# A change to a kernel

A Trainium2 kernel in Tile. Each change is traced through the code before it is run; then its result is given, and at the end why.

## The inputs

From the reference program:

~~~python
D_MODEL = 1024
BATCH = 1
SEQ = 2048
DEPTH = 1
DEC_BATCH = 1
DEC_SEQ = 64
PAST_LEN = 1024
CHUNK = 64
D_MIX = D_MODEL
HEAD_DIM = 64
D_ATTN = D_MIX // 2
D_CMLP = D_MIX - D_ATTN
N_HEADS = D_ATTN // HEAD_DIM
N_KV_HEADS = 2
GQA_GROUP = N_HEADS // N_KV_HEADS
D_KV = N_KV_HEADS * HEAD_DIM
WINDOW = 128
N_PREV_CHUNKS = WINDOW // CHUNK
ROPE_DIM = HEAD_DIM // 4
ROPE_THETA = 500000.0
CMLP_BLOCK = 128
CMLP_GROUP_DIM = 64
CMLP_GROUPS = D_CMLP // CMLP_GROUP_DIM
D_IN = D_ATTN + 2 * D_KV + 2 * D_CMLP
D_FF = ((-(-8 * D_MODEL // 3) + 255) // 256) * 256
ALPHA = (2 * DEPTH) ** 0.25
BETA = (8 * DEPTH) ** -0.25
LN_EPS = 1e-5
NEG_INF = -1e30
kernel_name = "hybrid_swa_sink_chunk_gmlp_stream_step"
_first_inputs = setup_inputs
_narrow_inputs = setup_inputs
~~~

## The kernel

This version passes the check below. Parts that the changes do not touch are left out, as marked.

~~~python
from contextlib import ExitStack
import concourse.bass as bass
import concourse.tile as tile
from concourse import mybir
from concourse._compat import with_exitstack
from concourse.masks import make_identity
F32 = mybir.dt.float32
F32R = mybir.dt.float32r
AF = mybir.ActivationFunctionType
ALU = mybir.AluOpType
AX = mybir.AxisListType
PSUM = bass.MemoryType.PSUM
DRAM = bass.MemoryType.DRAM
P = 128
D = 1024
KD = D // P
NP = 16
NT = 17
SEQ = 2048
DEC = 64
TOK = SEQ + DEC
DFF = 2816
NFF = DFF // P
ALPHA = 2.0 ** 0.25
# ... lines 25 to 33 stand in the diff
def hybrid_step(ctx: ExitStack, tc: tile.TileContext, x_prompt, x_sample, xT_prompt, xT_sample, cache_kT, cache_v, w_in,
                ln_v_g, ln_v_b, sinks, w_spatialT, vecs, w_out, w_gate_up, w_down, ln2_g, ln2_b, rope,
                y_prompt, y_sample, wk_p, wv_p, nk_s, nv_s, nvm_s):
    nc = tc.nc
    ctx.enter_context(tc.manual_schedule())
    x_prompt, x_sample = x_prompt[0], x_sample[0]
    cache_v = cache_v[0, 0]
    w_in, w_out, w_down = w_in[0], w_out[0], w_down[0]
    y_prompt, y_sample = y_prompt[0], y_sample[0]
    def x_rows(t):
# ... lines 44 to 54 stand in the diff
    nc.gpsimd.memset(neg_half, -0.5)
    ps1 = ctx.enter_context(tc.tile_pool(name="ps1", bufs=2, space=PSUM))
    warm = const.tile([P, 1], F32, name="warm")
    rstd_a = const.tile([P, NT], F32, name="rstd_a")
    vecT = const.tile([P, 32], F32, name="vecT")
    def rstd(out, var, m, pool):
        e = pool.tile([P, 1], F32, name="rs_e", tag="rs_e", bufs=4)
        nc.vector.tensor_scalar(e[:m], var, EPS, None, op0=ALU.add)
        nc.gpsimd.tensor_tensor(out=out, in0=e[:m], in1=neg_half[:m], op=ALU.pow)
    m1 = ExitStack()
    mp = m1.enter_context(tc.tile_pool(name="mp", bufs=2))
    def raw_tile(name):
        return mp.tile([P, 512], F32, name=name, tag="raw", bufs=4)
    PE, PP, PS, VR = 2, 2, 1, 3
    vv_t = {}
    x_t, xT, w_hl = {}, {}, {}
    def load_x(t):
        src = xT_prompt[t] if t < NP else xT_sample
        for h in range(2):
            x_t[t, h] = raw_tile("x").rearrange("p (k q) -> p k q", q=P)[:, :, :rows(t)]
            nc.sync.dma_start(out=x_t[t, h], in_=src[:, 4 * h:4 * h + 4])
    def split(hi, lo, src, on=None):
        nc.scalar.copy(hi, src)
        (on or nc.vector).tensor_tensor(out=lo, in0=src, in1=hi.bitcast(F32), op=ALU.subtract)
    w_raw = {}
    def step(g, k0):
        return 1 if g == "D" or (g == "A" and k0 == 0) else 1024 // GRP[g][1]
    def load_w(g):
        c0, n = GRP[g]
        kk = 2048 // n
        for k0 in range(0, KD, kk):
            st = step(g, k0)
            big = wp.tile([P, kk, n], F32, name=f"w{g}{k0}r", tag="W") if g != "D" else None
            for j in range(0, kk, st):
                raw = raw_tile("wraw").rearrange("p (k c) -> p k c", c=n) if g == "D" else big[:, j:j + st]
                nc.sync.dma_start(
                    out=raw, in_=w_in[(k0 + j) * P:(k0 + j + st) * P, c0:c0 + n].rearrange("(k p) c -> p k c", p=P))
                w_raw[g, k0 + j] = raw
            if g == "D":
                split_w(g, k0)
    def split_w(g, k0):
        n = GRP[g][1]
        kk = 2048 // n
        st = step(g, k0)
        hi = wp.tile([P, kk, n], F32R, name=f"w{g}{k0}h", tag="W")
        lo = wp.tile([P, kk, n], F32R, name=f"w{g}{k0}l", tag="W")
        for j in range(0, kk, st):
            split(hi[:, j:j + st], lo[:, j:j + st], w_raw.pop((g, k0 + j)))
            for i in range(st):
                w_hl[g, k0 + j + i] = (hi[:, j + i], lo[:, j + i])
    def xT_half(t, h):
        m = rows(t)
        hi = mp.tile([P, 4, P], F32R, name="xh", tag="xh", bufs=4)
        lo = mp.tile([P, 4, P], F32R, name="xl", tag="xl", bufs=4)
        split(hi[:, :, :m], lo[:, :, :m], x_t.pop((t, h)), nc.gpsimd if t > 1 else None)
        for j in range(4):
            xT[t, 4 * h + j] = (hi[:, j, :m], lo[:, j, :m])
    def mm3(out, parts):
        n = len(parts)
        for i, ((ah, al), (bh, bl)) in enumerate(parts):
            nc.tensor.matmul(out, ah, bh, start=(i == 0), stop=False)
            nc.tensor.matmul(out, ah, bl, start=False, stop=False)
            nc.tensor.matmul(out, al, bh, start=False, stop=(i == n - 1))
    def proj(t, g):
        n = GRP[g][1]
        pj = ps1.tile([P, 512], F32, name="pj", tag="pj")
        mm3(pj[:rows(t), :n], [(xT[t, k], w_hl[g, k]) for k in range(KD)])
        return pj
    qk_t, vd, uu, vm, kb, qT = {}, {}, {}, {}, {}, {}
    begun = {}
    def go(f, *a):
        g = begun.pop((f, a), None) or f(*a)
        if next(g, "end") is None:
            begun[f, a] = g
    def do_A(t):
        m = rows(t)
        pj = proj(t, "A")
# ... lines 132 to 134 left out
        nc.scalar.copy(qk[:m, 0:512].rearrange("p (j g d) -> p g j d", j=4, g=2),
                       pj[:m].rearrange("p (g j d) -> p g j d", g=2, j=4))
    def split_v(t, src, m):
        v = vd[t] = mp.tile([P, 2, 2, 64], F32R, name="vd", tag="vd", bufs=4)
        split(v[:m, :, 0], v[:m, :, 1], src.rearrange("p (g d) -> p g d", g=2))
# ... lines 140 to 143 left out
    def do_B(t):
        m = rows(t)
        pj = proj(t, "B")
        qk = qk_t[t]
        yield
        nc.scalar.copy(qk[:m, 512:640], pj[:m, 0:128])
        split_v(t, pj[:m, 128:256], m)
# ... lines 151 to 155 left out
        nc.vector.tensor_tensor(out=t1[:m], in0=xr[:, :, 0:16], in1=cs[:, 0:16].unsqueeze(1).to_broadcast([m, 10, 16]), op=ALU.mult)
        nc.vector.tensor_tensor(out=t2[:m, :, 0:8], in0=xr[:, :, 8:16], in1=cs[:, 16:24].unsqueeze(1).to_broadcast([m, 10, 8]), op=ALU.mult)
        nc.vector.tensor_tensor(out=t2[:m, :, 8:16], in0=xr[:, :, 0:8], in1=cs[:, 24:32].unsqueeze(1).to_broadcast([m, 10, 8]), op=ALU.mult)
        nc.vector.tensor_tensor(out=xr[:, :, 0:16], in0=t1[:m], in1=t2[:m], op=ALU.add)
        if t >= NP - 1:
            ko, vo = (wk_p, wv_p) if t < NP else (nk_s, nv_s)
            nc.gpsimd.dma_start(out=ko[0, 0], in_=qk[:m, 512:640].rearrange("p (g d) -> p g d", g=2))
            v = mp.tile([P, 512], F32, name="v", tag="vr", bufs=VR)[:, :P]
            nc.vector.tensor_copy(v[:m], pj[:m, 128:256])
            nc.gpsimd.dma_start(out=vo[0, 0], in_=v[:m].rearrange("p (g d) -> p g d", g=2))
    def qk_T(t):
        m = rows(t)
        qk = qk_t[t]
        pq = ps1.tile([P, 4, P], F32, name="qTp", tag="x", bufs=6)
        for j in range(4):
            nc.tensor.transpose(pq[:, j, :m], qk[:m, j * P:(j + 1) * P], ident[:m, :m])
        pk = ps1.tile([P, P], F32, name="kTp", tag="x", bufs=6)
        nc.tensor.transpose(pk[:, :m], qk[:m, 512:640], ident[:m, :m])
# ... lines 174 to 176 left out
        for g in range(2):
            own, other = slice(64 * g, 64 * g + 64), slice(64 - 64 * g, 128 - 64 * g)
            src = pq[own, :, :m].rearrange("p j (e q) -> p j e q", e=ne)
            hi = q[own, g, :ne].rearrange("p e j q -> p j e q")
            nc.scalar.copy(hi, src)
            nc.vector.tensor_tensor(out=q[other, g, :ne].rearrange("p e j q -> p j e q"), in0=src, in1=hi.bitcast(F32),
                                    op=ALU.subtract)
        yield
        split_k(t, slice(P, P + m), pk[:, :m])
        if t < NP - 1:
            nc.gpsimd.tensor_copy(key_buf(t + 1)[:, :, :, 0:P], key_buf(t)[:, :, :, P:2 * P])
    def split_k(t, cols, src):
        k = key_buf(t)
        for g in range(2):
            own, other = slice(64 * g, 64 * g + 64), slice(64 - 64 * g, 128 - 64 * g)
            nc.scalar.copy(k[own, g, 0, cols], src[own])
            nc.scalar.copy(k[other, g, 0, cols], src[own])
            for half in (own, other):
                nc.vector.tensor_tensor(out=k[half, g, 1, cols], in0=src[own], in1=k[own, g, 0, cols].bitcast(F32), op=ALU.subtract)
    v_t = {}
    def do_C(t):
        m = rows(t)
        pj = proj(t, "C")
# ... lines 200 to 204 left out
        nc.scalar.activation(uu[pr][:m, t % 2], pj[:m], AF.Gelu_apprx_tanh)
    def do_D(t):
        m = rows(t)
        pj = proj(t, "D")
        yield
        v = mp.tile([P, 512], F32, name="vr", tag="vr", bufs=VR)
        nc.scalar.activation(v[:m], pj[:m], AF.Gelu_apprx_tanh)
        v_t[t] = v
    def norm_vm(t):
        m, v = rows(t), v_t.pop(t)
        st = mp.tile([P, 6], F32, name="vst", tag="vst", bufs=2)
        nc.vector.bn_stats(st[:m], v[:m])
        mv = mp.tile([P, 2], F32, name="vmv", tag="vmv", bufs=2)
        nc.vector.bn_aggr(mv[:m], st[:m])
        rs = mp.tile([P, 1], F32, name="vrs", tag="vrs", bufs=2)
        rstd(rs[:m], mv[:m, 1:2], m, mp)
        yield
        nc.vector.tensor_scalar(v[:m], v[:m], mv[:m, 0:1], rs[:m], op0=ALU.subtract, op1=ALU.mult)
        nc.vector.tensor_tensor(out=v[:m], in0=v[:m], in1=lnv_g[:m], op=ALU.mult)
        nc.vector.tensor_tensor(out=vm[t // 2][:m, t % 2], in0=v[:m], in1=lnv_b[:m], op=ALU.add)
        if t == NP:
            nc.gpsimd.dma_start(out=nvm_s[0, 0].rearrange("t g d -> t (g d)"), in_=vm[t // 2][:m, 0])
    def gate(pr, h):
        ts_ = [t for t in (2 * pr, 2 * pr + 1) if t < NT]
        m, n = rows(ts_[0]), len(ts_)
        u, v = uu[pr], vm[pr]
        pg = ps1.tile([P, 4, 2, 64], F32, name="pg", tag="x", bufs=6)
# ... lines 232 to 235 left out
        for j in range(4):
            g = 4 * h + j
            nc.vector.scalar_tensor_tensor(
                out=u[:m, :n, g * 64:(g + 1) * 64], in0=pg[:m, j, :n], scalar=vecT[:m, g:g + 1],
                in1=u[:m, :n, g * 64:(g + 1) * 64], op0=ALU.add, op1=ALU.mult)
    def gate_norm(pr):
        ts_ = [t for t in (2 * pr, 2 * pr + 1) if t < NT]
        m = rows(ts_[0])
        co = co_t[pr] = uu.pop(pr)
        vm.pop(pr)
        for i, t in enumerate(ts_):
            sq = mp.tile([P, 512], F32, name="sq", tag="vr", bufs=VR)
            ss = mp.tile([P, 1], F32, name="css", tag="css", bufs=2)
            nc.scalar.activation(sq[:m], co[:m, i], AF.Square, accum_out=ss[:m])
            nc.vector.tensor_scalar(ss[:m], ss[:m], 1.0 / 512, None, op0=ALU.mult)
            rs = mp.tile([P, 1], F32, name="crs", tag="crs", bufs=2)
            rstd(rs[:m], ss[:m], m, mp)
            nc.vector.tensor_scalar(co[:m, i], co[:m, i], rs[:m], None, op0=ALU.mult)
    def gate_T(t):
        m, i = rows(t), t % 2
        co = co_t[t // 2]
        pc = ps1.tile([P, 4, P], F32, name="pc", tag="x", bufs=6)
        for j in range(4):
            nc.tensor.transpose(pc[:, j, :m], co[:m, i, j * P:(j + 1) * P], ident[:m, :m])
# ... lines 260 to 268 left out
    def attn_S(t, g):
# ... lines 270 to 272 left out
        sl = slice(0, 4) if odd else slice(0, 4, 2)
        ss = {}
        for p in range(2):
            s_ = ss[p] = ps1.tile([P, 384], F32, name="S", tag="x", bufs=6)
# ... lines 277 to 282 left out
        for p in range(2):
            s_ = ss[p]
# ... lines 285 to 298 left out
        for p in range(2):
            for e, sp in enumerate(both):
                i = 2 * p + e
                nc.scalar.activation(pe[:, p, sp[0]:sp[1]], ss[p][:, sp[0]:sp[1]], AF.Exp, scale=0.125,
                                     bias=nm[:, i:i + 1], accum_out=den[:, i:i + 1])
        soft[t, g] = es, den, pe
    def attn_N(t, g):
# ... lines 306 to 308 left out
        sl = slice(0, 4) if odd else slice(0, 4, 2)
# ... lines 310 to 316 left out
    def attn_T(t, g):
# ... lines 318 to 338 left out
        bl = slice(0 if t > 0 else 1, 2 if odd else 1)
        split(hi[:, bl], lo[:, bl], whole[:, bl])
        pT_t[t, g] = hi, lo, st
    def dup_v(t):
        vv = vv_t[t] = mp.tile([P, 2, 2, P], F32R, name="vv", tag="vv", bufs=1)
        for e, v in enumerate((vd[t], vd[t - 1]) if 0 < t < NP else (vd[t],)):
            for half in (slice(0, 64), slice(64, P)):
                nc.gpsimd.tensor_copy(vv[half, e].rearrange("p g d -> p (g d)"),
                                      v[64 * e:64 * e + 64].rearrange("p g s d -> p (g s d)"))
    def attn_PV(t, g):
        hi, lo, st = pT_t.pop((t, g))
        prev = vd[t - 1 if t < NP else "c"] if t > 0 else None
        o_t[t, g] = []
        for e in range(2 if spans(t)[1] else 1):
            o = ps1.tile([P, 2, 2, 64], F32, name=f"o{e}", tag="x", bufs=6)
            o_t[t, g].append(o)
# ... lines 355 to 358 left out
            if not e or t > 0:
                mm.append((vv_t[t][:, e, g], st[:, e]))
            for i, (v, x) in enumerate(mm):
                nc.tensor.matmul(o.rearrange("p a b q -> p (a b q)"), v, x, start=(i == 0), stop=(i == len(mm) - 1))
    def attn_O(t, g):
        os_ = o_t.pop((t, g))
# ... lines 365 to 367 left out
        sq = mp.tile([P, 512], F32, name="osq", tag="vr", bufs=VR)
        for e, o in enumerate(os_):
            rest = sq[0:64, 256 * e:256 * e + 256].rearrange("p (a b q) -> p a b q", a=2, b=2)
            nc.scalar.copy(rest, o[64:P])
            for hh in range(2):
                nc.vector.tensor_tensor(out=ca[64 * hh:64 * hh + 64, 2 * g:2 * g + 2, 64 * e:64 * e + 64],
                                        in0=o[0:64, :, hh], in1=rest[:, :, hh], op=ALU.add)
# ... lines 375 to 377 left out
        m = rows(t)
        sq = sq.rearrange("p (c q) -> p c q", c=4)[:, :, :m]
        nc.scalar.activation(sq, ca[:, :, :m], AF.Square)
        sr = sqr_t[t] = mp.tile([P, P], F32, name="sr", tag="sr", bufs=1)
        nc.vector.tensor_reduce(out=sr[:, :m], in_=sq.rearrange("p c q -> p q c"), op=ALU.add, axis=AX.X)
    def attn_end(t):
        m = rows(t)
        ca = ca_t.pop(t)
        nc.sync.dma_start(out=cat_d[t][:, 0:4, :m], in_=ca[:, :, :m])
        yield
        pr = ps1.tile([P, 2], F32, name="prm", tag="x", bufs=6)
        nc.tensor.matmul(pr[:m], sqr_t.pop(t)[:, :m], rms_w, start=True, stop=True)
# ... lines 390 to 401 left out
    nc.sync.dma_start(out=sk, in_=sinks[0:1, :].to_broadcast([P, 8]))
    rope_sb = mp.tile([P, NT, 32], F32, name="rope_sb", tag="rope", bufs=1)
# ... lines 404 to 406 left out
    load_w("C")
    xT_half(1, 1)
    lnv_g = mp.tile([P, 512], F32, name="lnv_g", tag="lnv_g", bufs=1)
    nc.sync.dma_start(out=lnv_g, in_=ln_v_g[0:1, :].to_broadcast([P, 512]))
# ... lines 411 to 413 left out
    for r in range(2):
        rs_ = slice(64 * r, 64 * r + 64)
        for e in range(2):
            nc.vector.tensor_scalar(nsink[rs_, :, e::2], sk[rs_].rearrange("a (g p r) -> a g p r", g=2, p=2)[:, :, :, r],
                                    -1.0, None, op0=ALU.mult)
    go(do_A, 0)
    go(do_A, 1)
    nc.scalar.copy(warm, neg_half)
    wsT = mp.tile([P, 8, P], F32, name="wsT", tag="wsT", bufs=1)
    nc.sync.dma_start(out=wsT, in_=w_spatialT)
    nc.sync.dma_start(out=vecT, in_=vecs)
    split_w("B", 0)
    go(do_B, 0)
    split_w("C", 0)
    go(do_A, 0)
    go(do_B, 1)
    split_w("C", 4)
# ... lines 431 to 440 left out
    load_w("D")
# ... lines 442 to 469 left out
    nc.sync.dma_start(out=lnv_b, in_=ln_v_b[0:1, :].to_broadcast([P, 512]))
# ... lines 471 to 485 left out
    def cache_tile():
        ck = raw_tile("ck")[:, :P]
        nc.sync.dma_start(out=ck, in_=cache_kT)
        split_k(NP, slice(0, P), ck)
# ... lines 490 to 493 left out
    def load_wo(hf, n):
        for j in range(4):
            raw = raw_tile("woraw")
            nc.sync.dma_start(out=raw, in_=w_out[(4 * hf + j) * P:(4 * hf + j + 1) * P, n * 512:(n + 1) * 512])
            wo_raw[hf, n, j] = raw
    wo_hl = {}
    def split_wo(hf, n, js):
        if js[0] == 0:
            wo_hl[hf, n] = [wp.tile([P, 4, 512], F32R, name=f"wo{hf}{n}{s}", tag="W") for s in "hl"]
        hi, lo = wo_hl[hf, n]
        for j in js:
            split(hi[:, j], lo[:, j], wo_raw.pop((hf, n, j)), nc.gpsimd if j > 1 else None)
            wo[n, 4 * hf + j] = (hi[:, j], lo[:, j])
    cat_t, xr_t, po_t = {}, {}, {}
    def m2_load(t):
        m = rows(t)
        s = wp.tile([P, 2, D], F32, name="catx", tag="W")
# ... lines 511 to 513 left out
    def m2_split(t, ks=range(KD)):
        m = rows(t)
        s = cat_t[t][:, 0].rearrange("p (k q) -> p k q", q=P)
        if ks[0] == 0:
            xr_t[t] = wp.tile([P, 2, KD, P], F32R, name="cathl", tag="W")
        c = xr_t[t]
        for k in ks:
            gcol = vecT[:, 8 + k:9 + k]
            nc.scalar.activation(c[:, 0, k, :m], s[:, k, :m], AF.Copy, scale=gcol)
            nc.vector.scalar_tensor_tensor(out=c[:, 1, k, :m], in0=s[:, k, :m], scalar=gcol,
                                           in1=c[:, 0, k, :m].bitcast(F32), op0=ALU.mult, op1=ALU.subtract)
    def m2_mm(t, n):
        m = rows(t)
        c = xr_t[t]
        po = po_t[t, n] = [ps1.tile([P, 512], F32, name=f"po{h}", tag="x", bufs=6) for h in range(2)]
        for h in range(2):
            mm3(po[h][:m], [((c[:, 0, k, :m], c[:, 1, k, :m]), wo[n, k]) for k in range(4 * h, 4 * h + 4)])
    def m2_add(t, n):
        m = rows(t)
        ts_ = cat_t[t][:m, 1, n * 512:(n + 1) * 512]
        po = po_t.pop((t, n))
        nc.scalar.activation(ts_, ts_, AF.Copy, scale=ALPHA)
        nc.vector.scalar_tensor_tensor(out=ts_, in0=po[0][:m], scalar=rstd_a[:m, t:t + 1], in1=ts_, op0=ALU.mult, op1=ALU.add)
        nc.vector.tensor_tensor(out=ts_, in0=po[1][:m], in1=ts_, op=ALU.add)
    def m2_ln(t):
        m = rows(t)
        tt = cat_t[t][:, 1]
        st = const.tile([P, 2, 6], F32, name="hst", tag="hst", bufs=2)
        for n in range(2):
            nc.vector.bn_stats(st[:m, n], tt[:m, n * 512:(n + 1) * 512])
        mv = const.tile([P, 2], F32, name="hmv", tag="hmv", bufs=2)
# ... lines 545 to 587 stand in the diff
                (-19, load, "b11", 0, 0), (-19, load, "b12", 0, 1), (-15, sub, "t", "b12", "b11"), (-7, put, 1, "b11"),
                (-5, put, 5, "t"), (-5, load, "b22", 1, 1), (-4, sub, "t", "b22", "t"), (-1, put, 6, "t"),
                (-4, sub, "b12", "b22", "b12"), (-2, put, 7, "b12"), (-1, load, "b21", 1, 0), (1, put, 2, "b21"),
                (0, sub, "t", "b21", "t"), (2, put, 4, "t"), (4, put, 3, "b22")):
            for kk in range(2):
                a = args if fn is load else args + [kk]
                if fn is load:
                    a = [args[0], kk] + args[1:]
                yield at_ + kk, lambda fn=fn, a=a: fn(*a)
    gu_raw, gu_src, wf = {}, {}, {}
    early, slabs = True, {}
    def slab(kind, n, make_):
        if not slabs.get(kind):
            t = make_()
            slabs[kind] = [t[:, i] for i in range(n)]
# ... lines 603 to 610 stand in the diff
            nc.sync.dma_start(out=raw, in_=w_gate_up[w, i])
            gu_raw[b, i, w] = raw
    def sources(b, i):
        g, u = gu_raw.pop((b, i, 0)), gu_raw.pop((b, i, 1))
        gu_src[b, i] = {1: g[:, 0:4], 2: g[:, 4:8], 4: u[:, 4:8], "u0": u[:, 0:4]}
    def sums(b, i):
        src = gu_src[b, i]
        for key, x, y, op in ((5, "u0", 4, ALU.add), (6, 5, 1, ALU.subtract), (7, 1, "u0", ALU.subtract)):
# ... lines 619 to 640 stand in the diff
        if new:
            acc[i, bank] = ps1.tile([P, 512], F32, name=f"acc{bank}", tag="x", bufs=6)
        ps = acc[i, bank][:, :n]
        for k in range(4):
            wh, wl, hh, hl = w[:, 0, k], w[:, 1, k], h[:, 0, k, :n], h[:, 1, k, :n]
            nc.tensor.matmul(ps, wh, hh, start=(new and k == 0), stop=False, skip_group_check=not new)
            nc.tensor.matmul(ps, wh, hl, start=False, stop=False, skip_group_check=not new)
            nc.tensor.matmul(ps, wl, hh, start=False, stop=(k == 3), skip_group_check=not new)
        def keep(key):
# ... lines 650 to 657 stand in the diff
            split(f[:, 0], f[:, 1], g)
        if prod == 1:
            keep("a0")
        elif prod == 6:
# ... lines 662 to 676 stand in the diff
            g = part.pop((i, "c12"))[:, :n]
            nc.scalar.activation(g, g, AF.Silu)
            out(1, g, part.pop((i, "c22"))[:, :n])
    order = []
    for b in range(NB):
        for i in range(NFF):
            order.append((b, i, 1))
# ... lines 684 to 686 left out
        order += [(b, NFF - 1, 4), (b, NFF - 1, 3)]
    EARLY = 6
    LOOK = 5
    made = 0
    def make(upto):
        nonlocal made
        while made < min(upto, len(order)):
            b, i, p = order[made]
            if p == 1 and made:
                sources(b, i)
                if made > EARLY:
                    sums(b, i)
            form(b, i, p)
            if made == EARLY:
                sums(0, 1)
            made += 1
            if p == 3:
                nx = b * NFF + i + 2
                if nx < NB * NFF:
                    load_gu(nx // NFF, nx % NFF)
    for t in range(2, NP):
        a = t - 1
        go(do_A, t)
        go(do_A, t)
        go(norm_vm, a)
        go(attn_S, a, 1)
# ... lines 713 to 715 left out
        if t + 1 < NT:
# ... lines 717 to 734 left out
        if t + 2 < NT:
# ... lines 736 to 742 left out
        if t + 1 < NT:
# ... lines 744 to 843 left out
    go(attn_T, 16, 0)
    go(gate, 8, 1)
    go(attn_T, 16, 0)
    split_wo(1, 1, (0, 1))
    go(gate, 8, 0)
    m2_add(0, 0)
# ... lines 850 to 855 stand in the diff
    go(attn_T, 16, 1)
    gate_norm(8)
    attn_PV(16, 0)
    m2_mm(1, 0)
    go(attn_T, 16, 1)
    m2_add(0, 1)
    go(attn_T, 16, 1)
    go(gate_T, 16)
    attn_PV(16, 1)
    m2_ln(0)
    go(gate_T, 16)
    m2_mm(1, 1)
    go(attn_O, 16, 0)
    go(attn_O, 16, 0)
    go(attn_O, 16, 1)
    m2_add(1, 0)
    go(attn_O, 16, 1)
    m2_add(1, 1)
    go(attn_end, 16)
    go(attn_end, 16)
    go(attn_end, 16)
    m1.close()
    fl = ExitStack()
    f1 = fl.enter_context(tc.tile_pool(name="f1", bufs=1))
    for t in range(NT - 4):
        if t > 1:
            for n in range(2):
                m2_mm(t, n)
                m2_add(t, n)
        if t:
            m2_ln(t)
        m2_load(t + 2)
        if t:
            m2_T(t - 1)
        m2_split(t + 2)
        if t == 4:
            nc.scalar.activation(warm, neg_half, AF.Silu)
        if t == 6:
            prep = [f for _, f in sorted(prep_steps(0), key=lambda e: e[0])]
        if t >= 6:
            for _ in range(4):
                prep.pop(0)()
        if t in (NT - 10, NT - 7):
            load_gu(0, (t - NT + 10) // 3)
    sources(0, 0)
    prep.pop(0)()
    m2_mm(13, 1)
    m2_add(13, 1)
    m2_T(12)
    m2_mm(13, 0)
    m2_add(13, 0)
    m2_ln(13)
    m2_load(15)
    m2_split(15)
    prep.pop(0)()
    sums(0, 0)
# ... lines 912 to 917 left out
    m2_ln(14)
# ... lines 919 to 921 left out
    make(2)
    m2_mm(15, 1)
    m2_add(15, 1)
    m2_ln(15)
    make(3)
    m2_mm(16, 0)
    make(EARLY - 1)
    m2_T(14)
    m2_add(16, 0)
    m2_mm(16, 1)
    m2_add(16, 1)
    m2_ln(16)
    make(EARLY)
    product(*order[0])
    m2_T(15)
    product(*order[1])
    product(*order[2])
    m2_T(16)
    product(*order[3])
    product(*order[4])
    make(EARLY)
    product(*order[5])
    assert not prep
    early = False
    wpool.close()
    f2 = fl.enter_context(tc.tile_pool(name="f2", bufs=1, side="right"))
    ln2g = f2.tile([P, D], F32, name="ln2g")
    nc.scalar.dma_start(out=ln2g, in_=ln2_g[0:1, :].to_broadcast([P, D]))
    ln2b = f2.tile([P, D], F32, name="ln2b")
# ... lines 951 to 981 stand in the diff
        s_["rs"] = f2.tile([P, 2], F32, name="yrs", tag="yrs", bufs=3)
        rstd(s_["rs"][:m, 0:1], s_["mv"][:m, 1:2], m, f2)
    def stats(s_, z, m, h):
        if h == 0:
            s_["st"] = f2.tile([P, 2, 6], F32, name="yst", tag="yst", bufs=3)
        nc.vector.bn_stats(s_["st"][:m, h], z[h][:m])
    def shift_of(s_, m):
# ... lines 989 to 1092 stand in the diff
        todo.setdefault(pos, []).append(f)
    start = {}
# ... lines 1095 to 1108 stand in the diff
            if last and c == NFF // 2 - 1:
                d_load, d_split = (-12, -8, -12, -11), (-5, -1, -6, -4)
            for h in range(2):
# ... lines 1112 to 1129 stand in the diff
    for pos in range(EARLY, len(order)):
        b, i, p = order[pos]
        make(pos + 1 + LOOK)
        product(b, i, p)
        for f in todo.pop(pos, []):
            f()
# ... lines 1136 to 1205 left out
def _rope_table():
# ... lines 1207 to 1209 left out
    pos = np.zeros((17, 128), f)
    pos[:16] = np.arange(2048, dtype=f).reshape(16, 128)
    pos[16, :64] = 1024 + np.arange(64, dtype=f)
    ang = pos[:, :, None] * inv
    c, s = np.cos(ang), np.sin(ang)
    return np.ascontiguousarray(np.concatenate([c, c, -s, s], -1).transpose(1, 0, 2).astype(f))
def _layout(inputs):
    import numpy as np
    a = {k: np.asarray(v) for k, v in inputs.items()}
    def features(x):
        return x.reshape(-1, KD, P).transpose(2, 1, 0)
    xp = a["x_prompt"][0].reshape(NP, P, KD, P).transpose(0, 3, 2, 1)
    cols = np.concatenate([a[n].reshape(-1, P) for n in ("b_spatial", "norm_attn_g", "norm_cmlp_g", "ln1_g", "ln1_b")]).T
    gu = a["w_gate_up"].reshape(KD, P, 2, NFF, P).transpose(2, 3, 1, 0, 4)
# ... lines 1224 to 1230 left out
def kernel(**inputs):
# ... lines 1232 to 1238 left out
    for name, a in _layout(inputs):
        arrays[f"in_{name}_dram"] = a
        args.append(nc.dram_tensor(f"in_{name}_dram", a.shape, _mybir.dt.from_np(a.dtype), kind="ExternalInput").ap())
    for i, (shape, dtype) in enumerate(_OUTS):
        dt = _mybir.dt.from_np(_np.dtype(dtype))
        args.append(nc.dram_tensor(f"out_{i}_dram", shape, dt, kind="ExternalOutput").ap())
# ... lines 1245 to 1247 left out
    return tuple(r.results[0][f"out_{i}_dram"] for i in range(len(_OUTS)))
~~~

## The check

Each version is built for the chip and then run in the instruction-level simulator with its race detector on. The run must end, and the outputs must be finite and agree with the reference within bounds. A version can fail by a data race, a semaphore race, a deadlock, NaN or inf, wrong values, a read of memory that it has not written, or a refusal by the build. The simulator fills memory that was never written with NaN and refuses most reads of bytes that still belong to an earlier tile. Tile gives a tile its slot at its first write; tiles of one tag take their slots in the order in which the code first writes them, while other ready work may be reordered; a deadlock over slots is found when the kernel is built.

## Change 1, to the kernel above

~~~diff
--- before.py
+++ after.py
@@ -25,9 +25,9 @@
 EPS = 1e-5
 GRP = {"A": (0, 512), "B": (512, 256), "C": (768, 512), "D": (1280, 512)}
 NB = 4
-TB = TOK // NB
-NH = TB // 2
-PARTS = [[(106 * i, min(106, TB - 106 * i)) for i in range(5)]] * 3 + [[(116 * i, min(116, TB - 116 * i)) for i in range(5)]]
+TB = (512, 512, 512, 576)
+NHX = TB[-1] // 2
+TILES = tuple(tuple(range(4 * b, 4 * b + (5 if b == NB - 1 else 4))) for b in range(NB))
 def rows(t):
     return P if t < NP else DEC
 @with_exitstack
@@ -44,11 +44,14 @@
         return x_prompt[t * P:(t + 1) * P] if t < NP else x_sample
     const = ctx.enter_context(tc.tile_pool(name="const", bufs=1))
     dram = ctx.enter_context(tc.tile_pool(name="dram", bufs=1, space=DRAM))
+    const.tile([P, 24], F32, name="pad")
+    edge = ctx.enter_context(tc.tile_pool(name="edge", bufs=1, side="right"))
+    edge.tile([P, 24], F32, name="edge")
     wpool = ExitStack()
     wp = wpool.enter_context(tc.tile_pool(name="wp", bufs=14, side="right"))
     cat_d = [dram.tile([P, KD, P], F32, name=f"cat_d{t}") for t in range(NT)]
-    y_d = [dram.tile([P, KD, TB], F32, name=f"y_d{b}") for b in range(NB - 1)]
-    h_d = [dram.tile([P, KD, TB], F32, name=f"h_d{b}") for b in range(NB)]
+    h_d = [dram.tile([P, KD, TB[b]], F32, name=f"h_d{b}") for b in range(NB)]
+    hy_d = [dram.tile([P, D], F32, name=f"hy_d{t}") for t in range(NT)]
     ident = const.tile([P, P], F32, name="ident")
     make_identity(nc, ident)
     neg_half = const.tile([P, 1], F32, name="neg_half")
@@ -545,43 +548,53 @@
         nc.vector.bn_aggr(mv[:m], st[:m])
         rs = const.tile([P, 1], F32, name="hrs", tag="hrs", bufs=2)
         rstd(rs[:m], mv[:m, 1:2], m, const)
-        nc.vector.tensor_scalar(tt[:m], tt[:m], mv[:m, 0:1], rs[:m], op0=ALU.subtract, op1=ALU.mult)
+        nc.vector.scalar_tensor_tensor(out=tt[:m], in0=tt[:m], scalar=mv[:m, 0:1], in1=gb_t["gb"][:m, 0], op0=ALU.subtract, op1=ALU.mult)
+        nc.vector.scalar_tensor_tensor(out=tt[:m], in0=tt[:m], scalar=rs[:m], in1=gb_t["gb"][:m, 1], op0=ALU.mult, op1=ALU.add)
+    gb_t = {}
+    def m2_gains():
+        gb = gb_t["gb"] = wp.tile([P, 2, D], F32, name="gb", tag="W")
+        for v in range(2):
+            for h in range(2):
+                pt = ps1.tile([P, 4, P], F32, name="gbp", tag="pj")
+                for j in range(4):
+                    c = 16 + 8 * v + 4 * h + j
+                    nc.tensor.transpose(pt[:, j], vecT[:, c:c + 1].to_broadcast([P, P]), ident)
+                nc.scalar.activation(gb[:, v, h * 512:(h + 1) * 512], pt.rearrange("p j q -> p (j q)"), AF.Copy, scale=ALPHA)
     def m2_T(t):
         m = rows(t)
         tt = cat_t[t][:, 1]
         hT = cat_t[t][:, 0].rearrange("p (k q) -> p k q", q=P)
         if t == NT - 1:
-            hT = f1.tile([P, KD, DEC], F32, name="hT", tag="hraw", bufs=4)
+            hT = f1.tile([P, KD, DEC], F32, name="hT", tag="hraw", bufs=3)
         for h in range(2):
             pt = ps1.tile([P, 4, P], F32, name="hTp", tag="pj")
             for j in range(4):
                 k = 4 * h + j
                 nc.tensor.transpose(pt[:, j, :m], tt[:m, k * P:(k + 1) * P], ident[:m, :m])
-            for j in range(4):
-                k = 4 * h + j
-                nc.scalar.activation(hT[:, k, :m], pt[:, j, :m], AF.Identity, scale=vecT[:, 16 + k:17 + k],
-                                     bias=vecT[:, 24 + k:25 + k])
-        a = t * P
-        while a < t * P + m:
-            b, o = divmod(a, TB)
-            n = min(TB - o, t * P + m - a)
-            nc.scalar.dma_start(out=h_d[b][:, :, o:o + n], in_=hT[:, :, a - t * P:a - t * P + n])
-            a += n
+            nc.scalar.activation(hT[:, 4 * h:4 * h + 4, :m], pt[:, :, :m], AF.Copy, scale=1.0 / ALPHA)
+        b = min(t // 4, NB - 1)
+        o = (t - 4 * b) * P
+        nc.scalar.dma_start(out=h_d[b][:, :, o:o + m], in_=hT[:, :, :m])
+        nc.scalar.dma_start(out=hy_d[t][:m], in_=tt[:m])
         del cat_t[t]
     forms = {}
     def prep_steps(b):
         t = {}
+        n = TB[b] // 2
+        def half_tile(name, bufs):
+            return f1.tile([P, 2 * NHX], F32, name=name, tag=name, bufs=bufs)[:, :2 * n].rearrange("p (k t) -> p k t", k=2)
         def load(key, kk, kh, sh):
-            t[key, kk] = f1.tile([P, 2, NH], F32, name="hraw", tag="hraw", bufs=4)
+            t[key, kk] = half_tile("hraw", 3)
             k0 = 4 * kh + 2 * kk
-            nc.sync.dma_start(out=t[key, kk], in_=h_d[b][:, k0:k0 + 2, sh * NH:(sh + 1) * NH])
+            nc.sync.dma_start(out=t[key, kk], in_=h_d[b][:, k0:k0 + 2, sh * n:(sh + 1) * n])
         def sub(out, x, y, kk):
             if (out, kk) not in t:
-                t[out, kk] = f1.tile([P, 2, NH], F32, name="hsum", tag="hsum", bufs=2)
+                t[out, kk] = half_tile("hsum", 2)
             nc.gpsimd.tensor_tensor(out=t[out, kk], in0=t[x, kk], in1=t[y, kk], op=ALU.subtract)
         def put(prod, key, kk):
             if kk == 0:
-                forms[b, prod] = f1.tile([P, 2, 4, NH], F32R, name=f"hf{prod}", tag=f"hf{prod}", bufs=1)
+                forms[b, prod] = f1.tile([P, 8 * NHX], F32R, name=f"hf{prod}", tag=f"hf{prod}", bufs=1)[:, :8 * n].rearrange(
+                    "p (s k t) -> p s k t", s=2, k=4)
             o = forms[b, prod][:, :, 2 * kk:2 * kk + 2]
             split(o[:, 0], o[:, 1], t[key, kk])
         for at_, fn, *args in (
@@ -603,8 +616,10 @@
         return slabs[kind].pop(0)
     def slab_form():
         return slab("form", 2, lambda: wp.tile([P, 2, 2, 4, P], F32R, name="wf", tag="W"))
+    spare = ["hraw", "hraw", "hraw", "hsum", "hsum", "hraw"]
     def slab_piece():
-        return f1.tile([P, 4, P], F32, name="wsum", tag="hraw", bufs=4)
+        tag = spare.pop(0)
+        return f1.tile([P, 4, P], F32, name="wsum", tag=tag, bufs=3 if tag == "hraw" else 2)
     def load_gu(b, i):
         for w in range(2):
             raw = f1.tile([P, KD, P], F32, name="guraw", tag="raw", bufs=4)
@@ -619,22 +634,25 @@
             src[key] = (slab_piece if early else lambda: f2.tile([P, 4, P], F32, name="wsum", tag="wsum", bufs=4))()
             nc.gpsimd.tensor_tensor(out=src[key], in0=src[x], in1=src[y], op=op)
     def form(b, i, prod):
-        f = (slab_form if early else lambda: f2.tile([P, 2, 4, P], F32R, name="wf", tag="wf", bufs=8))()
+        f = (slab_form if early else lambda: f2.tile([P, 2, 4, P], F32R, name="wf", tag="wf", bufs=7))()
         src = gu_src[b, i][prod]
         split(f[:, 0], f[:, 1], src, nc.gpsimd if prod in (1, 2) and made > EARLY else None)
         wf[b, i, prod] = f
         if prod == 6:
-            s4 = gu_src[b, i][3] = f1.tile([P, 4, P], F32, name="s4", tag="s4", bufs=1) if early else src
-            nc.gpsimd.tensor_tensor(out=s4, in0=gu_src[b, i][2], in1=src, op=ALU.subtract)
+            if not early:
+                gu_src[b, i][3] = src
+                nc.gpsimd.tensor_tensor(out=src, in0=gu_src[b, i][2], in1=src, op=ALU.subtract)
+        elif (b, i, prod) == (0, 0, 4):
+            src = gu_src[b, i][3] = f2.tile([P, 4, P], F32, name="wsum", tag="wsum", bufs=4)
+            for x, y, op in (("u0", 4, ALU.add), (3, 1, ALU.subtract), (2, 3, ALU.subtract)):
+                nc.gpsimd.tensor_tensor(out=src, in0=gu_src[b, i][x], in1=gu_src[b, i][y], op=op)
     ff, acc, part = {}, {}, {}
     def tmp(name):
-        if name not in ("a0", "a2"):
-            return f1.tile([P, NH], F32, name=name, tag="tmp", bufs=5)
         if early:
-            return f1.tile([P, NH], F32, name=name, tag="hsum", bufs=2)
-        return f2.tile([P, NH], F32, name=name, tag="tmp", bufs=3)
+            return slab("tmp", 7, lambda: wp.tile([P, 7, NHX], F32, name=name, tag="W"))
+        return f2.tile([P, NHX], F32, name=name, tag="tmp", bufs=6)
     def product(b, i, prod):
-        n = NH
+        n = TB[b] // 2
         w, h = wf.pop((b, i, prod)), forms[b, prod]
         bank = {1: "A", 6: "A", 7: "A", 4: "A", 2: "B", 5: "C", 3: "C"}[prod]
         new = prod in (1, 2, 5)
@@ -650,8 +668,8 @@
             part[i, key] = tmp(key)
             nc.scalar.copy(part[i, key][:, :n], ps)
         def add(key, to):
-            part[i, key] = tmp(key)
-            nc.vector.tensor_tensor(out=part[i, key][:, :n], in0=ps, in1=part.pop((i, to))[:, :n] if to != "a2" else part[i, to][:, :n], op=ALU.add)
+            part[i, key] = a = part.pop((i, to))
+            nc.vector.tensor_tensor(out=a[:, :n], in0=ps, in1=a[:, :n], op=ALU.add)
         def out(sh, g, u):
             nc.vector.tensor_tensor(out=g, in0=u, in1=g, op=ALU.mult)
             f = ff[b, i][:, :, sh * n:(sh + 1) * n]
@@ -662,15 +680,14 @@
             keep("a1")
         elif prod == 7:
             keep("a2")
-            c = acc[i, "C"][:, :n]
-            part[i, "c22"] = tmp("c22")
-            nc.vector.tensor_tensor(out=part[i, "c22"][:, :n], in0=c, in1=part.pop((i, "a2"))[:, :n], op=ALU.add)
+            part[i, "c22"] = a = part.pop((i, "a2"))
+            nc.vector.tensor_tensor(out=a[:, :n], in0=acc[i, "C"][:, :n], in1=a[:, :n], op=ALU.add)
         elif prod == 2:
             add("c11", "a0")
             g = part[i, "c11"][:, :n]
             nc.scalar.activation(g, g, AF.Silu)
         elif prod == 4:
-            ff[b, i] = f2.tile([P, 2, TB], F32R, name="ff", tag="ff", bufs=4)
+            ff[b, i] = f2.tile([P, 4 * NHX], F32R, name="ff", tag="ff", bufs=4)[:, :4 * n].rearrange("p (s t) -> p s t", s=2)
             out(0, part.pop((i, "c11"))[:, :n], ps)
         elif prod == 3:
             add("c12", "a1")
@@ -850,6 +867,7 @@
     dup_v(16)
     go(gate, 8, 0)
     split_wo(1, 1, (2, 3))
+    m2_gains()
     m2_split(1, range(4))
     m2_mm(0, 1)
     m2_split(1, range(4, 8))
@@ -951,31 +969,27 @@
     nc.scalar.dma_start(out=ln2b, in_=ln2_b[0:1, :].to_broadcast([P, D]))
     wd, d_raw = {}, {}
     def load_d(b, i, h):
-        raw = f2.tile([P, 512], F32, name="draw", tag="draw", bufs=4)
+        raw = f2.tile([P, 512], F32, name="draw", tag="draw", bufs=3)
         nc.sync.dma_start(out=raw, in_=w_down[i * P:(i + 1) * P, h * 512:(h + 1) * 512])
         d_raw[b, i, h] = raw
     def split_d(b, i, h):
         hl = f2.tile([P, 2, 512], F32R, name="wd", tag="wd", bufs=5)
         split(hl[:, 0], hl[:, 1], d_raw.pop((b, i, h)))
         wd[b, i, h] = hl
-    def down(b, c, j, s):
-        sl = slice(s * NH, (s + 1) * NH)
-        js = slice(j % 4 * P, (j % 4 + 1) * P)
-        on_x = (2 * j + s) % 3 == 2
+    def down(b, c, t, h, last=False):
+        m, o = rows(t), (t - 4 * b) * P
+        units[0] += 1
+        on_x = units[0] % 3 == 0
         pd = ps1.tile([P, 512], F32, name="pd", tag="x" if on_x else "pj", bufs=6 if on_x else 2)
-        mm3(pd[:, :NH], [((wd[b, i, j // 4][:, 0, js], wd[b, i, j // 4][:, 1, js]), (ff[b, i][:, 0, sl], ff[b, i][:, 1, sl]))
-                         for i in (2 * c, 2 * c + 1)])
-        y = yT[j][:, sl]
-        if c == 0:
-            nc.vector.scalar_tensor_tensor(out=y, in0=y, scalar=ALPHA, in1=pd[:, :NH], op0=ALU.mult, op1=ALU.add)
-        else:
-            nc.vector.tensor_tensor(out=y, in0=pd[:, :NH], in1=y, op=ALU.add)
-    yT = {}
-    def spill_y(b, j):
-        nc.sync.dma_start(out=y_d[b][:, j], in_=yT[j])
-    def new_y(b, j):
-        yT[j] = f2.tile([P, TB], F32, name="yT", tag="yT", bufs=KD)
-        nc.sync.dma_start(out=yT[j], in_=h_d[b][:, j])
+        mm3(pd[:m], [((ff[b, i][:, 0, o:o + m], ff[b, i][:, 1, o:o + m]), (wd[b, i, h][:, 0], wd[b, i, h][:, 1]))
+                     for i in (2 * c, 2 * c + 1)])
+        y = y_t[t][:m, h * 512:(h + 1) * 512]
+        nc.vector.tensor_tensor(out=y, in0=pd[:m], in1=y, op=ALU.add)
+    y_t, units = {}, [0]
+    def new_y(t):
+        m = rows(t)
+        y_t[t] = f2.tile([P, D], F32, name="y", tag="y", bufs=5)
+        nc.sync.dma_start(out=y_t[t][:m], in_=hy_d[t][:m])
     def moments(s_, m):
         s_["mv"] = f2.tile([P, 2], F32, name="ymv", tag="ymv", bufs=3)
         nc.vector.bn_aggr(s_["mv"][:m], s_["st"][:m])
@@ -989,104 +1003,86 @@
         mv, rs = s_["mv"], s_["rs"]
         nc.vector.scalar_tensor_tensor(out=rs[:m, 1:2], in0=mv[:m, 0:1], scalar=-1.0, in1=rs[:m, 0:1],
                                        op0=ALU.mult, op1=ALU.mult)
-    def y_rows(b, o, m, h):
-        t0 = b * TB + o
-        return (y_prompt[t0:t0 + m] if t0 < SEQ else y_sample)[:, h * 512:(h + 1) * 512]
-    def finish_steps(b, o, m):
-        z, s_ = [], {}
-        def fetch():
-            for h in range(2):
-                s_["y", h] = f1.tile([P, 4, 132], F32, name="yf", tag="hraw", bufs=4)
-                nc.sync.dma_start(out=s_["y", h][:, :, :m], in_=y_d[b][:, 4 * h:4 * h + 4, o:o + m])
-        def rows_of(h):
-            pt = ps1.tile([P, 512], F32, name="yTp", tag="pj")
-            for j in range(4):
-                nc.tensor.transpose(pt[:m, j * P:(j + 1) * P], s_["y", h][:, j, :m], ident)
-            z.append(f2.tile([P, 512], F32, name="z", tag="draw", bufs=4) if h == 0 else
-                     f1.tile([P, 2 * NH], F32, name="z", tag="hsum", bufs=2)[:, :512])
-            nc.scalar.copy(z[h][:m], pt[:m])
+    def y_out(t):
+        return y_prompt[t * P:(t + 1) * P] if t < NP else y_sample
+    def finish_steps(t):
+        s_, m = {}, rows(t)
+        def z(h):
+            return y_t[t][:, h * 512:(h + 1) * 512]
         def norm():
             shift_of(s_, m)
-            for h in range(2):
-                nc.scalar.activation(z[h][:m], z[h][:m], AF.Identity, scale=s_["rs"][:m, 0:1], bias=s_["rs"][:m, 1:2])
+            nc.scalar.activation(y_t[t][:m], y_t[t][:m], AF.Identity, scale=s_["rs"][:m, 0:1], bias=s_["rs"][:m, 1:2])
         def gain():
             for h in range(2):
-                nc.vector.tensor_tensor(out=z[h][:m], in0=z[h][:m], in1=ln2g[:m, h * 512:(h + 1) * 512], op=ALU.mult)
+                nc.vector.tensor_tensor(out=z(h)[:m], in0=z(h)[:m], in1=ln2g[:m, h * 512:(h + 1) * 512], op=ALU.mult)
         def shift():
             for h in range(2):
-                nc.gpsimd.tensor_tensor(out=z[h][:m], in0=z[h][:m], in1=ln2b[:m, h * 512:(h + 1) * 512], op=ALU.add)
-                nc.sync.dma_start(out=y_rows(b, o, m, h), in_=z[h][:m])
-        return [fetch, lambda: rows_of(0), lambda: (rows_of(1), stats(s_, z, m, 0)), lambda: stats(s_, z, m, 1),
-                lambda: moments(s_, m), norm, gain, shift]
+                nc.gpsimd.tensor_tensor(out=z(h)[:m], in0=z(h)[:m], in1=ln2b[:m, h * 512:(h + 1) * 512], op=ALU.add)
+            nc.sync.dma_start(out=y_out(t), in_=y_t.pop(t)[:m])
+        return [lambda: stats(s_, (z(0), z(1)), m, 0), lambda: (stats(s_, (z(0), z(1)), m, 1), moments(s_, m)), norm, gain, shift]
     zs, zp, zm = {}, {}, {}
-    def z_old(k, h):
-        o, m = PARTS[NB - 1][k]
-        pt = ps1.tile([P, 512], F32, name="yTp", tag="pj")
-        for j in range(4):
-            nc.tensor.transpose(pt[:m, j * P:(j + 1) * P], yT[4 * h + j][:, o:o + m], ident)
-        zs[k, h] = (f1.tile([P, 2 * NH], F32, name="z", **({"tag": "hraw", "bufs": 4} if k < 2 else {"tag": "hsum", "bufs": 2}))[:, :512]
-                    if k < 3 else f2.tile([P, 512], F32, name="z", tag="draw", bufs=4))
-        nc.scalar.copy(zs[k, h][:m], pt[:m])
     def z_mm(k, h, i):
-        o, m = PARTS[NB - 1][k]
+        t = TILES[-1][k]
+        m, o = rows(t), k * P
         i += NFF - 2
         if i == NFF - 2:
             zp[k, h] = ps1.tile([P, 512], F32, name="zp", tag="x", bufs=6)
+            zs[k, h] = y_t[t][:, h * 512:(h + 1) * 512]
         f, w, out = ff[NB - 1, i][:, :, o:o + m], wd[NB - 1, i, h], zp[k, h][:m]
         first, last = i == NFF - 2, i == NFF - 1
         nc.tensor.matmul(out, f[:, 0], w[:, 0], start=first, stop=False)
         nc.tensor.matmul(out, f[:, 0], w[:, 1], start=False, stop=False)
         nc.tensor.matmul(out, f[:, 1], w[:, 0], start=False, stop=last)
     def z_add(k, h):
-        m = PARTS[NB - 1][k][1]
+        m = rows(TILES[-1][k])
         z = zs[k, h]
         nc.vector.tensor_tensor(out=z[:m], in0=zp.pop((k, h))[:m], in1=z[:m], op=ALU.add)
     def z_stats(k, h):
-        m = PARTS[NB - 1][k][1]
+        m = rows(TILES[-1][k])
         stats(zm.setdefault(k, {}), (zs[k, 0], zs.get((k, 1))), m, h)
     def z_moments(k):
-        m = PARTS[NB - 1][k][1]
+        m = rows(TILES[-1][k])
         moments(zm[k], m)
         zm[k]["sub"] = zm[k]["mv"][:m, 0:1], ALU.subtract
     def z_sum(k, h):
-        m = PARTS[NB - 1][k][1]
+        m = rows(TILES[-1][k])
         if h == 0:
             zm[k] = {x: f2.tile([P, 2], F32, name=f"z{x}", tag=f"z{x}", bufs=3) for x in ("sum", "sq", "mv", "rs")}
         nc.scalar.activation(zs[k, h][:m], zs[k, h][:m], AF.Copy, accum_out=zm[k]["sum"][:m, h:h + 1])
     def z_mean(k):
-        m = PARTS[NB - 1][k][1]
+        m = rows(TILES[-1][k])
         sm, mv = zm[k]["sum"], zm[k]["mv"]
         nc.vector.tensor_scalar(mv[:m, 0:1], sm[:m, 0:1], sm[:m, 1:2], -1.0 / D, op0=ALU.add, op1=ALU.mult)
         zm[k]["sub"] = mv[:m, 0:1], ALU.add
     def z_sq(k, h):
-        m = PARTS[NB - 1][k][1]
-        sq = f2.tile([P, TB], F32, name="zsq", tag="yT", bufs=KD)
+        m = rows(TILES[-1][k])
+        sq = f2.tile([P, 512], F32, name="zsq", tag="wsum", bufs=4)
         nc.scalar.activation(sq[:m, :512], zs[k, h][:m], AF.Square, bias=zm[k]["mv"][:m, 0:1], accum_out=zm[k]["sq"][:m, h:h + 1])
     def z_var(k):
-        m = PARTS[NB - 1][k][1]
+        m = rows(TILES[-1][k])
         sq, mv = zm[k]["sq"], zm[k]["mv"]
         nc.vector.tensor_scalar(mv[:m, 1:2], sq[:m, 0:1], sq[:m, 1:2], 1.0 / D, op0=ALU.add, op1=ALU.mult)
         rstd(zm[k]["rs"][:m, 0:1], mv[:m, 1:2], m, f2)
     def z_dve(k, h):
-        o, m = PARTS[NB - 1][k]
+        m = rows(TILES[-1][k])
         z, s_, hs = zs[k, h], zm[k], slice(h * 512, (h + 1) * 512)
         mean, op = s_["sub"]
         nc.vector.scalar_tensor_tensor(out=z[:m], in0=z[:m], scalar=mean, in1=ln2g[:m, hs], op0=op, op1=ALU.mult)
         nc.vector.scalar_tensor_tensor(out=z[:m], in0=z[:m], scalar=s_["rs"][:m, 0:1], in1=ln2b[:m, hs], op0=ALU.mult, op1=ALU.add)
-        nc.sync.dma_start(out=y_rows(NB - 1, o, m, h), in_=z[:m])
+        nc.sync.dma_start(out=y_out(TILES[-1][k])[:, hs], in_=z[:m])
     def z_norm(k, h):
-        m = PARTS[NB - 1][k][1]
+        m = rows(TILES[-1][k])
         z, s_ = zs[k, h], zm[k]
         mean, op = s_["sub"]
         nc.vector.scalar_tensor_tensor(out=s_["rs"][:m, 1:2], in0=mean, scalar=-1.0 if op == ALU.subtract else 1.0, in1=s_["rs"][:m, 0:1],
                                        op0=ALU.mult, op1=ALU.mult)
         nc.scalar.activation(z[:m], z[:m], AF.Identity, scale=s_["rs"][:m, 0:1], bias=s_["rs"][:m, 1:2])
     def z_pool(k, h):
-        o, m = PARTS[NB - 1][k]
+        m = rows(TILES[-1][k])
         z, hs = zs[k, h], slice(h * 512, (h + 1) * 512)
         nc.gpsimd.tensor_tensor(out=z[:m], in0=z[:m], in1=ln2g[:m, hs], op=ALU.mult)
         nc.gpsimd.tensor_tensor(out=z[:m], in0=z[:m], in1=ln2b[:m, hs], op=ALU.add)
-        nc.sync.dma_start(out=y_rows(NB - 1, o, m, h), in_=z[:m])
+        nc.sync.dma_start(out=y_out(TILES[-1][k])[:, hs], in_=z[:m])
     make(EARLY + LOOK)
     todo = {}
     def at(pos, f):
@@ -1095,14 +1091,10 @@
     for pos, o in enumerate(order):
         start[o] = pos
     NO = len(order) // NB
-    for j in range(KD):
-        at((6, 7, 7, 6, 8, 6, 6, 11)[j], lambda j=j: new_y(0, j))
+    for t in TILES[0]:
+        at(6 + t, lambda t=t: new_y(t))
     for b in range(NB):
         first, last = b * NO, b == NB - 1
-        if b:
-            for k, e in enumerate(PARTS[b - 1]):
-                for q, f in enumerate(finish_steps(b - 1, *e)):
-                    at(first + (39, 53, 66, 81, 95)[k] + (0, 2, 3, 5, 5, 7, 7, 8)[q], f)
         for c in range(NFF // 2):
             p0 = start[b, 2 * c + 1, 3]
             d_load, d_split = (-8, -1, -5, -3), (-3, 5, -1, 4)
@@ -1112,18 +1104,20 @@
                 for i in (2 * c, 2 * c + 1):
                     at(p0 + d_load[2 * (i % 2) + h], lambda b=b, i=i, h=h: load_d(b, i, h))
                     at(p0 + d_split[2 * (i % 2) + h], lambda b=b, i=i, h=h: split_d(b, i, h))
-            if last and c == NFF // 2 - 1:
-                for k, h in ((k, h) for k in range(5) for h in range(2)):
-                    at(p0 + (-4, -3, -3, -1, -2, -1, -4, -2, 0, 0)[2 * k + h], lambda k=k, h=h: z_old(k, h))
-                break
-            for k in range(16):
-                pos = p0 + (2, 3, 5, 5, 6, 7, 8, 8, 9, 10, 11, 10, 12, 13, 14, 14)[k]
-                if last and c == NFF // 2 - 2:
-                    pos = p0 + (2, 2, 3, 3, 4, 2, 5, 5, 6, 6, 7, 7, 8, 7, 8, 11)[k]
-                at(pos, lambda b=b, c=c, k=k: down(b, c, k // 2, k % 2))
-                if c == NFF // 2 - 1 and not last and k % 2:
-                    at(pos + 3, lambda b=b, j=k // 2: spill_y(b, j))
-                    at(pos + 4, lambda b=b, j=k // 2: new_y(b + 1, j))
+            if c < NFF // 2 - 1:
+                where = (2, 3, 4, 5, 7, 8, 9, 10, 12, 13) if last else (2, 4, 5, 7, 9, 10, 12, 13)
+                for k, (h, t) in enumerate((h, t) for h in range(2) for t in TILES[b]):
+                    at(p0 + where[k], lambda b=b, c=c, t=t, h=h: down(b, c, t, h))
+            elif not last:
+                new = list(TILES[b + 1])
+                at(p0 + 3, lambda t=new.pop(0): new_y(t))
+                for k, t in enumerate(TILES[b]):
+                    for h in range(2):
+                        at(p0 + (6, 7, 8, 9, 10, 11, 12, 13)[2 * k + h], lambda b=b, c=c, t=t, h=h: down(b, c, t, h))
+                    steps = finish_steps(t)
+                    for q, f in zip((7, 8, 9, 10, 11), steps):
+                        at(p0 + 2 * k + q, f)
+                    at(p0 + 2 * k + 13, lambda t=new.pop(0): new_y(t)) if new else None
         if not last:
             for pos, f in prep_steps(b + 1):
                 at(first + NO - 1 + pos, f)
~~~

### Trace

**Step 1. Hunks.**
- `TB` becomes (512, 512, 512, 576), `NHX` = 288, and `TILES` replaces `PARTS`.
- Two 96-byte pads are added. `y_d` goes, and `hy_d` (17 DRAM tiles) comes.
- `m2_ln` applies gains from `gb` (one more "W" tile). `m2_T` scales by 1/ALPHA and stores both `h_d` and `hy_d`.
- `prep_steps`: tag "hraw" goes from 4 slots to 3, and tiles become flat and sliced. The step list that follows is unchanged.
- `slab_piece` uses `spare`. `form` has 7 "wf" slots late, and s4 is made at (0,0,4).
- `tmp` early uses a "W" slab of 7 pieces, and late 6 slots of f2. `add` works in place.
- `down` puts tokens on partitions. "y" has 5 slots and "draw" 3. `finish_steps` and `z_*` work on y tiles.

**Step 2. Shapes.** For b=3, n = 288: `[:, :8 * n]` is 2304 of 8*288, and ff takes `[:, :1152]` as 2 × 576. For b=0, n = 256, and ff takes 1024 as 2 × 512. Tile 16 has b = 3 and o = 512, and 512 + 64 = 576 fits `h_d[3]`. A product writes 288 fp32 and `down` writes 512 fp32, both within one bank. The shapes close.

**Step 3. Are the values right?** `gb` transposes a broadcast column: in[p,q] = v[p] gives out[q,p] = v[p], so each row carries the gain. Columns 16 to 23 are ln1_g and 24 to 31 ln1_b, by `cols`. The result is ALPHA*h. `hT` gets it times 1/ALPHA, and `hy_d` keeps ALPHA*h, the residual that `down` adds to. `m2_gains()` stands before `m2_ln(0)`. s4 becomes u0+u4, then minus 1, then 2 minus that, which equals the old 2 − (5 − 1). Both raw tiles are still held, because this form still reads them, and `load_gu` for i=2 comes only at p == 3. This agrees.

**Step 4. y tiles.** With p0 at the block end, k=0 has downs at +6 and +7. `stats` at +7 is appended after the second down, the shift with its pop comes at +11, and the next `new_y` at +13. Block 0 holds four tiles and the one from p0+3 makes five. Block 3 has five tiles: one at +3 and four at +13, +15, +17, +19, behind shifts at +11, +13, +15, +17. At k=3, `if new` guards the pop. This holds.

**Step 5. "wd" and "draw".** Five wd slots hold four tiles plus the next h=0 piece. The h=0 downs finish by +7 in the ordinary blocks (for `c` up to 8) and +7 in the last, before the split at +13. Raw tiles for ordinary c are at most three at once. In the last block, loads at 141 meet two tiles still unsplit (splits at 143 and 144), so one load waits. Those splits read data already loaded, so that wait ends.

**Step 6. "W".** In the m2 loop, wo takes 8, gb 1, cats t-1 to t+2 take 4 and xr t+1 takes 1, which is 14 of 14. At `make(2)` the live tiles are wo 8, gb, cats 14, 15, 16 and xr 15, 16, again 14, and a form slab is the fifteenth. It waits for `m2_mm(15, 1)`, which stands later but on TensorE, whose operands are already made. That is a stall rather than a visible cycle. The omitted lines near 912 to 921 hide the exact spacing.

**Step 7. Can three "hraw" slots carry the unchanged list?** Sorted, the first four steps are b11/0, b12/0, b11/1, b12/1, all loads into "hraw". Last readers:
- b11/0: `put 1` at -7.
- b11/1: `put 1` at -6.
- b12/0: `put 7` at -2.

With four slots every load had one. With three, load b12/1 at -18 waits for `put(1, "b11", 0)` at -7.

For block 0, t=6 pops the four loads. At t=7, `m2_load(9)` and `m2_split(9)` precede the pop of put 1. The queue used by `m2_load` is left out.

For block 1's preparation the printed lines suffice. The visible positions fit `order` with NO = 154, one block ending at 153 and `start[b, 19, 3]` at 139. These positions are inferred, since lines 684 to 686 are absent.
- Load b12/1 is issued on sync at 153 − 18 = 135.
- At c=9, `load_d(b, 18, 1)` is issued on sync at 138.
- Its `split_d` stands at 139 + 5 = 144, a ScalarE copy and a VectorE subtract.
- `put 1` for b11/0 stands at 146, on the same two engines.

If queues keep code order, the chain closes: the sync load at 135 waits for the put at 146, the put stands behind the split at 144, and the split waits for the load at 138 behind 135 on sync. The Trainium skill says the ScalarE and VectorE queues are strict FIFO. What could break the cycle is the builder moving ready work ahead, which is allowed in general, though the kernel enters `tc.manual_schedule()`. With free reordering, put 1 does not depend on b12/1 and the remaining loads also proceed.

**Step 8. The early `tmp` slab.** `slab("tmp", 7, lambda: wp.tile(...))` is 8064 bytes in an 8192-byte slot. Which pieces outlive the pool? Product 1 keeps a0 and product 2 makes c11 in the same bytes. Form (0,0,4) uses f2 without asking `early`, so product 4 runs after `wpool.close()` and reads c11 (or product 2 reads a0) from the closed pool. Previously these pieces were in f1, which stays open. `f2` opens on the same right side at once. If the slab's release waits for all readers, f2 tiles over it wait for product 4, while product 4 needs f2's `wf` and `ff`. Whether the exact addresses meet cannot be formed from the printed lines. This is a second hazard, pointing to a cycle.

**Step 9. `slab_piece`.** `sums(0, 0)` takes three hraw pieces. `sums(0, 1)` runs at made == 6, when `early` is false. Their forms precede `m2_T(16)`, so its hT gets a slot. This closes.

**Step 10. Weighing.** Arithmetic and shapes hold. Two places remain: the fourth hraw load with three slots, whose cycle closes unless loads are reordered, and slab pieces outliving their pool. Both are slot faults, and the first that the build would meet is a circular wait. Reordering by the builder could still let the version through. The forecast is a deadlock over slots, with moderate confidence.

Verdict before the run: it deadlocks (chance of passing: 42 in 100).

### Result

The version deadlocked.

~~~text
DeadlockException: Deadlock detected!
Tile hraw_6676 (needed by I-6677, InstDMACopy from kernel.py::589) is waiting for a slot of tag 'hraw' (without tag= or offset=, a tile's tag is its name) of pool 'f1' (bufs=3); all of that tag's slots are held by hraw_6670, hraw_6672, hraw_6674.
If the tiles on a line above must be live at the same time, raise bufs= for their tag or give some of them another tag.
  line 1239, in kernel: with _tile.TileContext(nc) as tc:
~~~

## Trying a fix

Step 7 found it: hraw_6670, hraw_6672 and hraw_6674 hold bufs=3, and hraw_6676 is `b12`/1. Consecutive numbers point to t == 6. Each load now follows its slot's last reader. Step 8's separate hazard is mended too: early `tmp` pieces move to `f1`.

~~~diff
--- before.py
+++ after.py
@@ -599,13 +599,14 @@
             split(o[:, 0], o[:, 1], t[key, kk])
         for at_, fn, *args in (
-                (-19, load, "b11", 0, 0), (-19, load, "b12", 0, 1), (-15, sub, "t", "b12", "b11"), (-7, put, 1, "b11"),
-                (-5, put, 5, "t"), (-5, load, "b22", 1, 1), (-4, sub, "t", "b22", "t"), (-1, put, 6, "t"),
-                (-4, sub, "b12", "b22", "b12"), (-2, put, 7, "b12"), (-1, load, "b21", 1, 0), (1, put, 2, "b21"),
-                (0, sub, "t", "b21", "t"), (2, put, 4, "t"), (4, put, 3, "b22")):
+                ((-19, -18), load, "b11", 0, 0), ((-7, -6), put, 1, "b11"), ((-19, -7), load, "b12", 0, 1),
+                ((-15, -6), sub, "t", "b12", "b11"), ((-5, -4), put, 5, "t"), ((-4, -1), sub, "b12", "b22", "b12"),
+                ((-2, -1), put, 7, "b12"), ((-5, -2), load, "b22", 1, 1), ((-4, -1), sub, "t", "b22", "t"),
+                ((-1, 0), put, 6, "t"), ((1, 2), put, 2, "b21"), ((-1, 1), load, "b21", 1, 0),
+                ((0, 2), sub, "t", "b21", "t"), ((2, 3), put, 4, "t"), ((4, 5), put, 3, "b22")):
             for kk in range(2):
                 a = args if fn is load else args + [kk]
                 if fn is load:
                     a = [args[0], kk] + args[1:]
-                yield at_ + kk, lambda fn=fn, a=a: fn(*a)
+                yield at_[kk], lambda fn=fn, a=a: fn(*a)
     gu_raw, gu_src, wf = {}, {}, {}
     early, slabs = True, {}
@@ -650,5 +651,5 @@
     def tmp(name):
         if early:
-            return slab("tmp", 7, lambda: wp.tile([P, 7, NHX], F32, name=name, tag="W"))
+            return slab("tmp", 2, lambda: f1.tile([P, 2, NHX], F32, name=name, tag="hsum", bufs=2))
         return f2.tile([P, NHX], F32, name=name, tag="tmp", bufs=6)
     def product(b, i, prod):
~~~

At most three "hraw" tiles are live at every load, all puts keep their positions, and the list still has 30 steps. The early products keep at most four pieces, which fill the two idle "hsum" slots of 2304 bytes and outlive `wpool`. No space is added. The risk is a hidden fault elsewhere: the "W" pressure of step 6, PSUM tags in left-out lines, or the SBUF total. Chance of passing: 70 in 100.

The patched version deadlocked.

~~~text
DeadlockException: Deadlock detected!
Tile guraw_7874 (needed by I-7875, InstDMACopy from kernel.py::627) is waiting for a slot of tag 'raw' of pool 'f1' (bufs=4); all of that tag's slots are held by guraw_6790, guraw_6792, guraw_7126, guraw_7128.
Tile cathl_7521 (needed by I-7522, InstActivation from kernel.py::525) is waiting for a slot of tag 'W' of pool 'wp' (bufs=14); all of that tag's slots are held by cathl_7441, catx_7199, catx_7310, catx_7438, catx_7518, gb_5887, wo00h_5506, wo00l_5507, wo01h_5800, wo01l_5801, wo10h_5644, wo10l_5645, wo11h_5862, wo11l_5863.
Tile po0_7603 (needed by I-7605, InstMatmult from kernel.py::118) is waiting for a slot of tag 'x' of pool 'ps1' (bufs=6); all of that tag's slots are held by po0_7466, po0_7492, po0_7555, po1_7467, po1_7493, po1_7556.
[cut]
~~~

### A second try, on top of the first

The "hraw" wait is gone; a fault that it hid now shows. `cathl_7521` needs a fifteenth "W" slot: eight wo tiles, `gb_5887`, four catx and `cathl_7441` fill 14. The change's `gb` is the extra one. By the numbers these are likely cats 13 to 16, `m2_split(16)` standing before tile 14's adds and `m2_T(13)` after it. The split blocks ScalarE, so the adds cannot free their PSUM tiles. All six "x" slots are po pairs; `po0_7603`, likely `m2_mm(15, 1)`, waits for them, and that product would free `cathl_7441`. `guraw_7874` likely only follows; the rest is cut. Releasing cat 13 before the split is one cure. Calling `m2_T(13)` after `sums(0, 0)` does that and keeps `gb`; a guard makes the left-out later call do nothing.

~~~diff
--- before.py
+++ after.py
@@ -562,4 +562,6 @@
                 nc.scalar.activation(gb[:, v, h * 512:(h + 1) * 512], pt.rearrange("p j q -> p (j q)"), AF.Copy, scale=ALPHA)
     def m2_T(t):
+        if t not in cat_t:
+            return
         m = rows(t)
         tt = cat_t[t][:, 1]
@@ -929,4 +931,5 @@
     prep.pop(0)()
     sums(0, 0)
+    m2_T(13)
     m2_mm(14, 0)
     m2_mm(14, 1)
~~~

With cat 13 gone, the split of tile 16 makes eight wo tiles, `gb`, three cats and two cathl: 14 of 14. The first form slab then waits for `m2_mm(15, 1)`, whose PSUM slots are freed by earlier adds, and the second for `m2_mm(16, 0)`. No memory is added. What remains at risk is the reading of the left-out lines, the cut part of the message and faults in the later blocks, none reached so far. Chance of passing: 72 in 100.

The patched version passed the check.

The pass bears out both slot cures together; `cathl_7521` shows that a second fault stood behind the first. The patch cures both for the check. It gives up early loads of `b12`/1, `b22`/1 and `b21`/1, and runs `m2_T(13)` earlier. The second try guessed at left-out lines, and its guard leaves a dead call there that is better deleted. The `tmp` move was not tested alone, nor anything on a chip.

## Why change 1 failed

Tiles of one tag take slots in code order, and a slot comes free only at its holder's last use. If, for every holder, queued work ahead of that use needs the waiting instruction, and the order is fixed, as under `tc.manual_schedule()` here, the build stops. `bufs=4` covered the four leading loads. "W" held exactly 14 at `m2_split(16)`, by the likely order of the left-out lines: eight wo, four cats, two cathl; `gb` made that 15, and the next release stood behind the split.

On a chip. The build stops while the instructions are being ordered, so no program exists and nothing reaches a chip.

The trace in hindsight. Step 7 decided the first fault: three slots, four leading loads, first release at put 1. Its mechanism is right, but it left block 0 open and closed the cycle in block 1, whereas the consecutive ids point to block 0 at t == 6. Its positions 135 and 146 recount from NO = 154, but `start[b, 19, 3]` = 139 is one too low. The loop appends product 1 first, the first pass leaves out products 4 and 3, and product 4 of (0, 0) must precede its product 3, so (0, 0, 3) stands at 7 at the earliest and (b, 19, 3) at 140. The load and the split then stand at 139 and 145 or later, still between 135 and 146, so the chain is the same.

Step 5 shares the slip: its split positions 143 and 144 become 144 and 145, which leaves its conclusion unchanged. Its placing of the "wd" splits at +13 does not hold at the tail. With (3, 19, 3) at 140, the splits for `c` = 10 of the last block stand at 147, 148, 149 and 152, and the one at 152 waits for the h=1 `down` at 153. The patched version passes, so that wait ends.

Step 6 had the "W" pressure but looked for it at `make(2)`, with cats 14, 15 and 16. The run of the first try shows four catx tiles held when a cathl was due: a real cycle before that point, in the left-out lines that the step had named as hidden. Step 8's hazard, early `tmp` pieces read after `wpool.close()`, is not settled by any run, since the first try moved them to `f1` together with its cure; the patched version lacks it. The results settle the doubt about reordering: no reordering by the builder let the fourth load through.

To carry over. When a change lowers `bufs` of a tag but leaves its step list alone, or adds a long-lived tile to a full tag, count at each first write the tiles first written so far, that one included, whose last use is still to come. If they exceed the slots, check which work stands between in queue order, in the first block and at the tail as well as in later blocks.
